# A change to a kernel

A Trainium2 kernel in raw Bass. Each change is traced through the code before it is run; then its result is given, and at the end why.

## The inputs

From the reference program:

~~~python
D_MODEL = 1024
BATCH = 1
SEQ = 512
DEPTH = 1
RET_HEADS = 4
RET_DK = 64
RET_DV = 128
RET_CHUNK = 128
DSA_HEADS = 8
DSA_KV_HEADS = 2
DSA_HD = 64
IDX_HEADS = 8
IDX_HD = 64
TOPK_MAX = 256
Q_BLOCK = 128
N_EXPERTS = 32
TOP_K = 4
D_EXPERT = D_MODEL
SWIGLU_LIMIT = 7.0
SWIGLU_ALPHA = 1.702
MOE_BLOCK = 128
EPS = 1e-6
RET_W = RET_HEADS * RET_DV
DSA_W = DSA_HEADS * DSA_HD
MIX_W = RET_W + DSA_W
IN_SPLITS = (RET_HEADS * RET_DK,
             RET_HEADS * RET_DK,
             RET_W,
             RET_W,
             DSA_HEADS * DSA_HD,
             DSA_KV_HEADS * DSA_HD,
             DSA_KV_HEADS * DSA_HD,
             IDX_HEADS * IDX_HD,
             IDX_HD,
             IDX_HEADS)
IN_COLS = sum(IN_SPLITS)
kernel_name = 'hybrid_retention_dsa_moe_layer'
_drawn_inputs = setup_inputs
def setup_inputs(seed: int = 0) -> dict:
    key = jax.random.key(seed)
    ks = jax.random.split(key, 16)
    f32 = jnp.float32
    def nrm(k, shape, scale):
        return jax.random.normal(k, shape, f32) * scale
    return {
        'x': nrm(ks[0], (BATCH, SEQ, D_MODEL), 1.0),
        'c': nrm(ks[1], (BATCH, D_MODEL), 1.0),
        'ada_w': nrm(ks[2], (DEPTH, D_MODEL, 6 * D_MODEL), 0.5 * D_MODEL ** -0.5),
        'ada_b': nrm(ks[3], (DEPTH, 6 * D_MODEL), 0.02),
        'norm1_g': 1.0 + nrm(ks[4], (DEPTH, D_MODEL), 0.02),
        'w_in': nrm(ks[5], (DEPTH, D_MODEL, IN_COLS), D_MODEL ** -0.5),
        'mix_scale': 1.0 + nrm(ks[6], (DEPTH, MIX_W), 0.02),
        'w_o': nrm(ks[7], (DEPTH, MIX_W, D_MODEL), MIX_W ** -0.5),
        'norm2_g': 1.0 + nrm(ks[8], (DEPTH, D_MODEL), 0.02),
        'router_w': nrm(ks[9], (DEPTH, D_MODEL, N_EXPERTS), D_MODEL ** -0.5),
        'router_b': nrm(ks[10], (DEPTH, N_EXPERTS), 0.01),
        'w_gu': nrm(ks[11], (DEPTH, N_EXPERTS, D_MODEL, 2 * D_EXPERT), D_MODEL ** -0.5),
        'b_gu': nrm(ks[12], (DEPTH, N_EXPERTS, 2 * D_EXPERT), 0.01),
        'w_down': nrm(ks[13], (DEPTH, N_EXPERTS, D_EXPERT, D_MODEL), D_EXPERT ** -0.5),
        'b_down': nrm(ks[14], (DEPTH, N_EXPERTS, D_MODEL), 0.01),
        'final_g': 1.0 + nrm(ks[15], (D_MODEL,), 0.02),
    }
def setup_inputs(seed=0):
    import zlib
    import numpy as np
    out = dict(_drawn_inputs(seed))
    spreads = {}
    factors = {'norm1_g': 3.105,
     'mix_scale': 6.937,
     'norm2_g': 11.527,
     'router_b': 21.462,
     'b_gu': 43.538,
     'b_down': 180.167,
     'final_g': 22.802}
    for name, (base, spread) in spreads.items():
        noise = np.random.default_rng([zlib.crc32(name.encode()), seed]).standard_normal(out[name].shape)
        drawn = base * np.exp(spread * noise) if base else spread * noise
        out[name] = __import__('jax').numpy.asarray(drawn.astype(out[name].dtype))
    for name, factor in factors.items():
        out[name] = (out[name] * factor).astype(out[name].dtype)
    return out
~~~

## The kernel

This version passes the check below. Parts that the changes do not touch are left out, as marked.

~~~python
import math
from contextlib import ExitStack
import numpy as np
import concourse.bass as bass
from concourse import mybir
ALU = mybir.AluOpType
ACT = mybir.ActivationFunctionType
AX = mybir.AxisListType
F32 = mybir.dt.float32
F32R = mybir.dt.float32r
BF16 = mybir.dt.bfloat16
I32 = mybir.dt.int32
U32 = mybir.dt.uint32
P = 128
D = 1024
S = 512
T = S // P
KD = D // P
EPS = 1e-6
RH, RDV = 4, 128
AH, AG, HD = 8, 2, 64
# ... lines 22 to 24 left out
K = 4
# ... lines 26 to 36 left out
SLOT = 2048
SLOTS = 6
SEQUENCE = "A" * 8 + "WWWBBBWBWBBW" + "BWBBW" * 2 + "BBWBWB" + "OOOO"
LOAD_A, LOAD_W, LOAD_B, LOAD_O = [[n for n, m in enumerate(SEQUENCE) if m == which] for which in "AWBO"]
# ... lines 41 to 46 left out
A_VEC = 0
A_HT = A_VEC + 1
# ... lines 49 to 53 left out
A_AK = A_SC + 3 * IH
A_AV = A_AK + 1
A_AQ = A_AV + 1
# ... lines 57 to 74 stand in the diff
RET_FROM = 5
SPLIT_EVERY = 3
H_DVE = 5
def build(nc, x, c, ada_w, ada_b, norm1_g, w_in, mix_scale, w_o, norm2_g, router_w, router_b,
# ... lines 79 to 83 left out
    xn2_dram = nc.dram_tensor("xn2_rows", (S, D), F32, kind="Internal").ap()
    g_dram = nc.dram_tensor("g_rows", (2, D), F32, kind="Internal").ap()
    y_dram = nc.dram_tensor("expert_rows", (S * K, D), F32, kind="Internal").ap()
    ctx = ExitStack()
    with ctx:
        def sb(name, shape, dt=F32):
            return ctx.enter_context(nc.sbuf_tensor(name, shape, dt))
        def sem(name):
            return ctx.enter_context(nc.semaphore(name))
        banks = ctx.enter_context(nc.psum_tensor("bank", [P, 4096], F32))
        bank = [banks[:, 512 * i:512 * i + 512] for i in range(8)]
        ring = sb("ring", [P, SLOTS * SLOT])
        xs = sb("xs", [P, T, D])
        AREA = 18440
        area = sb("area", [P, AREA])
        area_at = nc.sbuf_base - 4 * AREA
        def view(at, *dims):
            n = int(np.prod(dims))
            assert at + n <= AREA, (at, dims)
            v = area[:, at:at + n]
            if len(dims) == 2:
                v = v.rearrange("p (a b) -> p a b", a=dims[0])
            if len(dims) == 3:
                v = v.rearrange("p (a b c) -> p a b c", a=dims[0], b=dims[1])
            return v
        iqT = view(0, 4, S)
        rqT, rkT = view(0, 2, S), view(1024, 2, S)
        ikT = view(2048, S)
        akT = view(2560, S)
# ... lines 113 to 125 stand in the diff
        pr = view(9760, 4, 2, S)
        NEG_AT = [0, 128, 384, 768]
        neg = view(13856, 1280)
        rel = view(15136, 3, S)
# ... lines 130 to 132 left out
        decay = view(15136, RH, S)
        sq = view(17184, 512)
        g_row = view(17408, D)
# ... lines 136 to 153 left out
        ident = sb("ident", [P, P])
        ones = sb("ones", [P, P])
# ... lines 156 to 158 left out
        after = dist[:, P:2 * P]
# ... lines 160 to 165 left out
        vecT = sb("vecT", [P, 72])
        cs = sb("cs", [P, KD])
        csig = sb("csig", [P, KD])
        sc_c = sb("sc_c", [P, KD])
        modA = sb("modA", [P, 16])
        modB = sb("modB", [P, 16])
        a1 = sb("a1", [P, KD])
        a2 = sb("a2", [P, KD])
# ... lines 174 to 201 left out
        e_hi = sb("e_hi", [P, PARTS, SLOT], F32R)
        e_lo_at = [nc.sbuf_base, nc.sbuf_base + 4 * SLOT, area_at, area_at + 4 * SLOT]
        e_lo = [nc.alloc_sbuf_tensor_at(f"e_lo{n}", [P, SLOT], F32R, offset=at) for n, at in enumerate(e_lo_at)]
        act_hi = nc.alloc_sbuf_tensor_at("act_hi", [P, KD, P], F32R, offset=area_at + 4 * 5632)
        act_lo = nc.alloc_sbuf_tensor_at("act_lo", [P, KD, P], F32R, offset=area_at + 4 * 6656)
        with ExitStack() as first:
            h_lo = first.enter_context(nc.sbuf_tensor("h_lo", [P, KD, S], F32R))
            h_hi = first.enter_context(nc.sbuf_tensor("h_hi", [P, KD, S], F32R))
        ring_more = sb("ring_more", [P, 2 * SLOT])
        with ExitStack() as second:
            hT = second.enter_context(nc.sbuf_tensor("hT", [P, KD, S], F32))
# ... lines 213 to 219 stand in the diff
        hot32 = routes[:, 1024:1152].rearrange("p (t e) -> p t e", e=E)
        tabT = routes[:, 1280:1408]
# ... lines 222 to 227 left out
        landed = [sem(f"landed{i}") for i in range(SLOTS)]
        raw_in = [sem(f"raw_in{i}") for i in range(SLOTS)]
# ... lines 230 to 236 stand in the diff
        dve_full, dve_taken = sem("dve_full"), sem("dve_taken")
        dve_step, act_step, pool_step = sem("dve_step"), sem("act_step"), sem("pool_step")
# ... lines 239 to 242 left out
        mod_full = sem("mod_full")
        affine_ready = sem("affine_ready")
        rel_added, rgsig_ready = sem("rel_added"), sem("rgsig_ready")
        decay_raw, decay_ready = sem("decay_raw"), sem("decay_ready")
        g_bias_in, g_stored = sem("g_bias_in"), sem("g_stored")
# ... lines 248 to 278 left out
        def slot(n):
            s = n % SLOTS
            return ring[:, s * SLOT:(s + 1) * SLOT]
# ... lines 282 to 303 left out
        def abank(j):
            return bank[j % 3]
        def hbank(k):
            return bank[1 + k % 7]
        def dbank(j):
            return bank[3] if j == D_RG + T - 1 else bank[4 + j % 3]
        class Opening:
            def __init__(self, i):
                self.i, self.n0 = i, CHUNKS * i
            def at(self, c):
# ... lines 314 to 316 left out
            def landed(self, c):
                s = self.raw_slot(c)
                return raw_in[s], 16 * ((self.n0 + c + 4) // SLOTS + (1 if s >= 4 else 0))
        class Later:
            def __init__(self, i):
                self.i = i
            def at(self, c):
# ... lines 324 to 326 left out
            def landed(self, c):
# ... lines 328 to 336 left out
        def _(sp):
            sp.dma_start(cs[:], c.rearrange("o (p k) -> p (o k)", p=P)).then_inc(small_in, 16)
            sp.dma_start(vec_in[0:48, :], ada_b.rearrange("o (j p) -> (o j) p", p=P)).then_inc(small_in, 16)
            sp.dma_start(vec_in[48:56, :], norm1_g.rearrange("o (j p) -> (o j) p", p=P)).then_inc(small_in, 16)
            sp.dma_start(vec_in[56:64, :], norm2_g.rearrange("o (j p) -> (o j) p", p=P)).then_inc(small_in, 16)
            sp.dma_start(vec_in[64:72, :], mix_scale.rearrange("o (j p) -> (o j) p", p=P)).then_inc(small_in, 16)
            for t in range(T):
                sp.dma_start(xs[:, t, :], x[t * P:(t + 1) * P, :]).then_inc(x_in[t], 16)
            def load(n, dst, src):
                sp.dma_start(dst, src).then_inc(landed[n % SLOTS], 16)
# ... lines 347 to 349 left out
            WIN_COLS = [None, 2304, 2560, 2048, None, None, 0, 256, 1024, 1280, 512, 768]
            def slot_free(n):
                which = SEQUENCE[n]
# ... lines 353 to 360 stand in the diff
                if i == 0:
                    d = wcols(n, 136)
                    sp.dma_start(d[:, :, 0:64], win[:, :, 2816:2880]).then_inc(key_in, 16)
                    sp.dma_start(d[:, :, 64:128], win[:, :, 2816:2880]).then_inc(key_in, 16)
                    load(n, d[:, :, 128:136], win[:, :, 2880:2888])
                elif i in (4, 5):
                    d = wcols(n)
                    for a in range(2):
                        for b in range(2):
                            at = 1536 + PAIRS[2 * (i - 4) + a][b] * HD
                            q = sp.dma_start(d[:, :, (2 * a + b) * HD:(2 * a + b + 1) * HD],
                                             win[:, :, at:at + HD])
                            if (a, b) == (1, 1):
                                q.then_inc(landed[n % SLOTS], 16)
                            else:
                                q.then_inc(query_in[i - 4], 16)
                else:
                    at = WIN_COLS[i]
                    load(n, wcols(n), win[:, :, at:at + 256])
            for n, which in enumerate(SEQUENCE):
                if n >= SLOTS:
                    slot_free(n - SLOTS)
                if which == "A":
                    k = LOAD_A.index(n)
                    load(n, slot(n), ada[:, k, 0:2048])
# ... lines 386 to 392 stand in the diff
                    load(n, slot(n).rearrange("p (k n) -> p k n", k=2), wo[:, 2 * i:2 * i + 2, :])
            def gu_chunk(period, c, e):
                s = period.raw_slot(c)
                sp.dma_start(raw(s), w_gu[e, c * P:(c + 1) * P, :]).then_inc(raw_in[s], 16)
            def down_chunk(period, c, q, e):
                s = period.raw_slot(c)
                src = w_down[e, 2 * q * P:(2 * q + 2) * P, :].rearrange("(p k) n -> p k n", k=2)
                sp.dma_start(raw(s).rearrange("p (k n) -> p k n", k=2), src).then_inc(raw_in[s], 16)
            def raw_free(period, c):
                sp.wait_ge(lo_ready, period.at(c) - (SLOTS - 1))
            def opening(i, e):
                period = Opening(i)
                for c in range(GU):
# ... lines 406 to 412 stand in the diff
                        sp.wait_ge(dve_full, D_["o31"] + 1)
                    gu_chunk(period, c, e)
# ... lines 415 to 431 left out
            sp.wait_ge(tables_ready, 1)
# ... lines 433 to 442 left out
            sp.wait_ge(all_scattered, 1)
# ... lines 444 to 447 left out
            for n in range(2 * T):
                t, cols = n // 2, half_cols(n)
                sp.wait_ge(out_ready, n + 1)
                sp.dma_start(out[t * P:(t + 1) * P, cols], xs[:, t, cols]).then_inc(out_done, 16)
            sp.wait_ge(out_done, 16 * 2 * T)
        @block.gpsimd
        def _(pool):
            steps = [0]
            def done(ins):
                steps[0] += 1
                ins.then_inc(pool_step, 1)
                pool.wait_ge(pool_step, steps[0])
# ... lines 460 to 462 left out
            done(nc.gpsimd.affine_select(out=ident[:], in_=ones[:], compare_op=ALU.is_equal, fill=0.0, base=0,
# ... lines 464 to 466 left out
            done(nc.gpsimd.iota(dist[:], pattern=[[1, S]], base=-384, channel_multiplier=-1,
                                allow_small_or_imprecise_dtypes=True))
            done(nc.gpsimd.iota(tok4[:], pattern=[[P * K, T], [1, K]], base=1, channel_multiplier=K,
                                allow_small_or_imprecise_dtypes=True))
            for b in range(4):
# ... lines 472 to 494 stand in the diff
            for h in range(RH):
                pool.wait_ge(decay_raw, 2 + h)
                nc.gpsimd.affine_select(out=decay[:, h, 0:P], in_=decay[:, h, 0:P], compare_op=ALU.is_ge, fill=0.0,
                                        base=0, pattern=[[1, P]], channel_multiplier=-1).then_inc(decay_ready, 1)
            done(nc.gpsimd.affine_select(out=after, in_=ones[:], compare_op=ALU.is_gt, fill=0.0, base=0,
# ... lines 500 to 502 left out
            done(nc.gpsimd.memset(q_mod, 0.0))
            for off in (-64, -32, 0, 32, 64, 96):
# ... lines 505 to 513 stand in the diff
            pool.wait_ge(values_taken, 4)
            pool.dma_start(rw, router_w.rearrange("(k p) e -> p k e", p=P)).then_inc(router_in, 16)
            pool.dma_start(rb[:], router_b[0].partition_broadcast(P)).then_inc(router_in, 16)
# ... lines 517 to 520 left out
            pool.dma_start(g2_row, g_dram[1].partition_broadcast(P)).then_inc(last_rows_in, 16)
            pool.dma_start(fg_row, final_g.partition_broadcast(P)).then_inc(last_rows_in, 16)
# ... lines 523 to 532 left out
            def choose_bias(sel, at, ready):
                pool.tensor_copy(sel[:], hot96[:, at].broadcast_to((96, P))).then_inc(ready, 1)
# ... lines 535 to 592 left out
        def _(a):
            steps = [0]
            def done(ins):
                steps[0] += 1
                ins.then_inc(act_step, 1)
                a.wait_ge(act_step, steps[0])
            def copy(dst, src, scale=1.0):
                return nc.scalar.activation(dst, src, ACT.Copy, scale=scale)
# ... lines 601 to 603 left out
            nc.scalar.activation(csig[:], cs[:], ACT.Sigmoid).then_inc(csig_ready, 1)
# ... lines 605 to 608 left out
            copy(nmax[:, 0, 0:1], ident[:, 0:1]).then_inc(y_ready, 1)
            nc.scalar.activation(rt[:, 0:T], ss[:, 0:T], ACT.Sqrt, scale=1.0 / D, bias=epsc[:]).then_inc(rms_root, 1)
            a.wait_ge(rms_inv, 1)
            for t in range(T):
                copy(xn[:, t, :], xs[:, t, :], ri[:, t:t + 1]).then_inc(xn_ready, 1)
# ... lines 614 to 630 stand in the diff
                    if h // 2 in (4, 5):
                        a.wait_ge(query_in[h // 2 - 4], 48)
                if h >= AHEAD:
                    a.wait_ge(*half_done(h - AHEAD))
                copy(split_half(w_hi, h), w_half(h)).then_inc(w_hi_ready, 1)
            w_hi_part(0)
            w_hi_part(1)
            a.wait_ge(affine_ready, 1)
            for k in range(KD):
                j = A_HT + k
                a.wait_ge(act_full, j + 1)
                if k < H_DVE:
                    affine(h_hi[:, k, :], hbank(k)[:], a1[:, k:k + 1], modA[:, k:k + 1]).then_inc(act_taken, 1)
                else:
                    affine(h_whole[k], hbank(k)[:], a1[:, k:k + 1], modA[:, k:k + 1]).then_inc(act_taken, 1)
                    a.wait_ge(act_taken, j + 1)
                    copy(h_hi[:, k, :], h_whole[k]).then_inc(h_hi_ready, 1)
            for h in range(2, AHEAD):
                w_hi_part(h)
            def take(j, dst, scale=1.0, src=None):
                a.wait_ge(act_full, j + 1)
                copy(dst, abank(j)[:] if src is None else src, scale).then_inc(act_taken, 1)
# ... lines 653 to 660 left out
            for n in range(3 * IH):
                t = 1 + n // IH
                a.wait_ge(act_full, A_SC + n + 1)
                if n >= 3:
                    a.wait_ge(rel_added, n - 2)
                nc.scalar.activation(rel[:, n % 3, 0:(t + 1) * P], abank(A_SC + n)[:, 0:(t + 1) * P],
                                     ACT.Relu).then_inc(act_taken, 1)
            take(A_AK, akT)
            w_hi_part(10)
            take(A_AV, avT)
            w_hi_part(11)
            for m in range(4):
                if m == 0:
                    a.wait_ge(scales_ready, AH)
                take(QUERY[m], aqT[:, m, :], q_scale[:, m:m + 1])
                w_hi_part(12 + m)
                if m == 0:
                    take(A_VT, av, 1.0, abank(A_VT)[:].rearrange("p (t n) -> p t n", t=T))
# ... lines 679 to 690 stand in the diff
                    a.wait_ge(dve_taken, D_RG + t - 1)
                nc.scalar.activation(rel[:, t % 2, :], dbank(D_RG + t)[:], ACT.Sigmoid).then_inc(rgsig_ready, 1)
            a.wait_ge(rel_added, 3 * IH)
            sigmoid_rg(0)
            sigmoid_rg(1)
# ... lines 696 to 701 stand in the diff
            for h in range(RH):
                nc.scalar.activation(decay[:, h, :], decay[:, RH - 1, :], ACT.Exp,
                                     scale=LOG_G[h]).then_inc(decay_raw, 1)
            for h in range(RH):
                b = bank[3 + 4 * (h % 2)]
                a.wait_ge(ro_full, h + 1)
                for n in range(T):
# ... lines 709 to 714 stand in the diff
                    a.wait_ge(logits_taken, 2 * i + b + 1)
                    p = pr[:, i % 4, b, 0:w]
                    nc.scalar.activation(p, p, ACT.Exp, scale=-1.0, bias=nmax[:, i % 4, b:b + 1],
                                         accum_out=psum_[:, i % 4, b:b + 1]).then_inc(prob_ready, 1)
            def turned(i):
                q, t = divmod(i, T)
# ... lines 721 to 723 left out
                copy(prT[:, 2 * (q % 2), 0:t + 1, t * P:(t + 1) * P],
                     bank[4][:, 0:(t + 1) * P].rearrange("p (m n) -> p m n", n=P)).then_inc(turned_even, 1)
            def values_out(half):
                a.wait_ge(values_full, 2 * half + 2)
                for n in range(2):
                    k = 4 + 2 * n + half
                    copy(hT[:, k, :], bank[6 + n][:], vecT[:, 64 + k:65 + k]).then_inc(values_taken, 1)
            def retention_out(k):
                j = A_MIX + k
                a.wait_ge(act_full, j + 1)
                copy(hT[:, k, :], abank(j)[:], vecT[:, 64 + k:65 + k]).then_inc(act_taken, 1)
# ... lines 735 to 747 left out
            def normal(t):
# ... lines 749 to 753 left out
                copy(xn2[:, t, :], xs[:, t, :], ri[:, t:t + 1]).then_inc(xn2_ready, 1)
            def h2(t):
                for half in range(2):
                    j = A_H2 + 2 * t + half
                    a.wait_ge(act_full, j + 1)
# ... lines 759 to 851 left out
        def _(pe):
            def free(j):
                if j >= 3:
                    pe.wait_ge(act_taken, j - 2)
            def dfree(j):
                if j >= 3 and j != D_RG + T - 1:
                    pe.wait_ge(dve_taken, j - 2)
            def have(n):
                pe.wait_ge(landed[n % SLOTS], 16 * (n // SLOTS + 1))
# ... lines 861 to 874 stand in the diff
                    mm = pe.transpose(hbank(k)[:, t * P:(t + 1) * P], xn[:, t, k * P:(k + 1) * P], ident[:])
                mm.then_inc(act_full, 1)
            def exact(o, left_hi, left_lo, right_hi, right_lo, first, last):
                pe.matmul(o, left_hi, right_hi, start=first, stop=False)
# ... lines 879 to 884 stand in the diff
                for k in range(KD):
                    if h == 0:
                        pe.wait_ge(h_lo_ready, k + 1)
                    mm = exact(abank(j)[0:width, :], wh[:, k, :], wl[:, k, :], h_hi[:, k, :], h_lo[:, k, :],
                               k == 0, k == KD - 1)
                mm.then_inc(act_full, 1)
# ... lines 891 to 895 left out
            pe.wait_ge(act_taken, A_IW + 1)
            for t in range(T):
                mm = pe.transpose(abank(A_IT)[:, t * IH:(t + 1) * IH], iwT[:, t * P:(t + 1) * P], ident[0:IH, 0:IH])
            mm.then_inc(act_full, 1)
            pe.wait_ge(act_taken, A_IQ + 4)
            for n in range(3 * IH):
# ... lines 902 to 905 left out
                pe.matmul(abank(j)[:, 0:(t + 1) * P], iqT[lo:lo + HD, h // 2, t * P:(t + 1) * P],
                          ikT[lo:lo + HD, 0:(t + 1) * P], start=True, stop=True).then_inc(act_full, 1)
# ... lines 908 to 910 left out
            free(A_VT)
            pe.wait_ge(act_taken, A_AV + 1)
            for t in range(T):
                mm = pe.transpose(abank(A_VT)[:, t * P:(t + 1) * P], avT[:, t * P:(t + 1) * P], ident[:])
            mm.then_inc(act_full, 1)
            for m in range(1, 4):
                by_feature(QUERY[m], 8 + m)
            for m in range(2):
# ... lines 919 to 924 stand in the diff
                    kk = slice(k * P, (k + 1) * P)
                    mm = exact(o.rearrange("p (s n) -> p s n", s=2), h_hi[:, k, rows], h_lo[:, k, rows],
# ... lines 927 to 932 stand in the diff
                    if c == 1:
                        mm.then_inc(dve_full, 1)
# ... lines 935 to 956 stand in the diff
                for m in range(T):
                    j = D_RS + h * T + m
                    dfree(j)
                    pe.matmul(dbank(j)[:, 0:RS_W[m]], rkT[lo:lo + HD, h // 2, m * P:(m + 1) * P],
                              rqT[lo:lo + HD, h // 2, m * P:S], start=True, stop=True).then_inc(dve_full, 1)
                b = bank[3 + 4 * (h % 2)]
# ... lines 963 to 969 stand in the diff
                        at = RS_AT[m] + (n - m) * P
                        mm = pe.matmul(b[:, n * P:(n + 1) * P], rs[:, h % 2, at:at + P],
                                       rv[:, m, h * P:(h + 1) * P], start=(m == 0), stop=(m == n))
                mm.then_inc(ro_full, 1)
            def logits(i):
                q, t = divmod(i, T)
# ... lines 976 to 992 left out
            def values(q):
# ... lines 994 to 997 left out
                for m in range(T):
                    for b, h in enumerate(PAIRS[q]):
                        at = HD * (h % 2)
# ... lines 1001 to 1003 left out
            def turn_retention(k):
# ... lines 1005 to 1008 left out
                mm.then_inc(act_full, 1)
            pe.wait_ge(act_taken, A_RV + 2 * T)
            pe.wait_ge(ro_taken, RH)
            pe.wait_ge(dve_taken, D_RS + T * RH)
# ... lines 1013 to 1039 left out
            def turn_rows(t):
                pe.wait_ge(xn2_ready, t + 1)
                for half in range(2):
                    j = A_H2 + 2 * t + half
                    free(j)
                    for q in range(4):
                        at = (4 * half + q) * P
# ... lines 1047 to 1136 left out
            def down(period, c0):
# ... lines 1138 to 1145 left out
                for n in range(DN):
                    c = c0 + n
                    pe.wait_ge(lo_ready, period.at(c) + 1)
                    for k in range(2):
                        kk = 2 * n + k
# ... lines 1151 to 1209 left out
        def _(v):
            steps = [0]
            def done(ins):
                steps[0] += 1
                ins.then_inc(dve_step, 1)
# ... lines 1215 to 1250 stand in the diff
            for k in range(KD):
                if k < H_DVE:
                    v.wait_ge(act_taken, A_HT + k + 1)
                    ts(h_whole[k], hbank(k)[:], a1[:, k:k + 1], modA[:, k:k + 1], ALU.mult,
                       ALU.add).then_inc(h_copied, 1)
# ... lines 1256 to 1258 left out
                tt(h_lo[:, k, :], h_whole[k], h_hi[:, k, :].bitcast(F32), ALU.subtract).then_inc(h_lo_ready, 1)
            for h in range(2, 10):
                w_lo_part(h)
            for n in range(3 * IH):
# ... lines 1263 to 1265 left out
                v.wait_ge(act_taken, A_SC + n + 1)
                stt(out=o, in0=rel[:, n % 3, 0:w], scalar=iw[:, t, h:h + 1],
                    in1=future[:, S - w:S] if h == 0 else o, op0=ALU.mult, op1=ALU.add).then_inc(rel_added, 1)
                v.wait_ge(rel_added, n + 1)
            def lo(period, c):
                v.wait_ge(hi_ready, period.at(c) + 1)
                tt(e_lo[c % PARTS][:], raw(period.raw_slot(c)), e_hi[:, c % PARTS, :].bitcast(F32),
                   ALU.subtract).then_inc(lo_ready, 1)
            def x_rest(i):
                for half in range(2):
                    v.wait_ge(xhi_ready, i * 2 + (half + 1))
                    at = slice(4 * half, 4 * half + 4)
                    tt(x_lo[:, at, :], xgT[:, at, :], x_hi[:, at, :].bitcast(F32), ALU.subtract).then_inc(xlo_ready, 1)
            def act_rest(i):
                for half in range(2):
                    v.wait_ge(ahi_ready, i * 2 + (half - 1))
                    at = slice(4 * half, 4 * half + 4)
                    tt(act_lo[:, at, :], bank[6 + half].rearrange("p (k n) -> p k n", k=4),
                       act_hi[:, at, :].bitcast(F32), ALU.subtract).then_inc(alo_ready, 1)
            for t in range(1, T):
                w = (t + 1) * P
                o = score[:, SC_AT[t]:SC_AT[t] + w]
                for r in range(N_SEL // 8):
                    h, rest = divmod((t - 1) * (N_SEL // 8) + r, SPLIT_EVERY)
                    if rest == 1 and h + 10 < W_HALVES:
                        w_lo_part(h + 10)
                    cur = o if r == 0 else work[:, 0:w]
                    done(nc.vector.max(mx8[:], cur))
# ... lines 1294 to 1315 stand in the diff
                    v.wait_ge(ro_full, h - 1)
                for m in range(T):
                    j = D_RS + h * T + m
                    v.wait_ge(dve_full, j + 1)
                    tt(rs[:, h % 2, RS_AT[m]:RS_AT[m] + RS_W[m]], dbank(j)[:, 0:RS_W[m]],
                       decay[:, h, 0:RS_W[m]], ALU.mult).then_inc(dve_taken, 1)
            def biased(i):
                q, t = divmod(i, T)
# ... lines 1324 to 1333 left out
            def normalised(i):
# ... lines 1335 to 1338 left out
                for b in range(2):
                    p = pr[:, i % 4, b, 0:w]
                    ts(p, p, pinv[:, i % 4, b:b + 1], None, ALU.mult).then_inc(norm_ready, 1)
            def turned(i):
                q, t = divmod(i, T)
                v.wait_ge(turned_full, 2 * i + 2)
                if q >= 2:
                    v.wait_ge(values_full, q - 1)
# ... lines 1347 to 1352 stand in the diff
                    biased(i)
                if i == RET_FROM:
                    v.wait_ge(ro_summed, 1)
                    done(nc.vector.reciprocal(ri[:], rt[:]))
                for r in range(2 * (i - RET_FROM), 2 * (i - RET_FROM) + 2):
                    if 0 <= r < T * RH:
                        o = rgs[:, r // RH, (r % RH) * P:(r % RH + 1) * P]
                        stt(out=o, in0=ro[:, r // RH, r % RH, :], scalar=ri[:, r:r + 1], in1=o,
                            op0=ALU.mult, op1=ALU.mult).then_inc(ret_ready, 1)
# ... lines 1362 to 1366 left out
            def residual(t, q):
                j = D_[f"o{t}{q}"]
                o = xs[:, t, q * 512:(q + 1) * 512]
                v.wait_ge(dve_full, j + 1)
                tt(tmp, dbank(j)[:], g_row[:, q * 512:(q + 1) * 512], ALU.mult).then_inc(dve_taken, 1)
                v.wait_ge(dve_taken, j + 1)
                tt(o, o, tmp, ALU.add).then_inc(x2_ready, 1)
# ... lines 1374 to 1377 left out
            def choose(t):
                j = D_[f"l{t}"]
                v.wait_ge(dve_full, j + 1)
                tt(lgt[:, t, :], dbank(j)[:, 0:E], rb[:], ALU.add).then_inc(dve_taken, 1)
                v.wait_ge(dve_taken, j + 1)
# ... lines 1383 to 1388 left out
                nc.vector.tensor_reduce(hot32[:, t, :], o.rearrange("p k e -> p e k"), AX.X,
                                        ALU.add).then_inc(hot_ready, 1)
            def place(t):
                c4 = slice(t * K, (t + 1) * K)
                j = D_[f"c{t}"]
                v.wait_ge(dve_full, j + 1)
# ... lines 1395 to 1408 left out
                at = (t % 2) * K
# ... lines 1410 to 1567 left out
~~~

## The check

Each version is built for the chip and then run in the instruction-level simulator with its race detector on. The run must end, and the outputs must be finite and agree with the reference within bounds. A version can fail by a data race, a semaphore race, a deadlock, NaN or inf, wrong values, a read of memory that it has not written, or a refusal by the build. The simulator fills memory that was never written with NaN and refuses most reads of bytes that still belong to an earlier tile. The race detector takes semaphore waits and drains, with what follows from them, as order. Queue order serves between TensorE's matmuls and transposes, except in the row-tile case below; on another engine it does not order a compute instruction's write after an earlier compute instruction's read, whatever the distance. It also counts as data races, when nothing orders them, two engines on one PSUM bank and 32-partition quadrant, reads included; two matmuls from different row tiles of one tiling mode into one bank and quadrant; and two Pool instructions in which different Q7 cores both read or both write the same 16 partitions, the cores being counted from each operand's start partition. A wait on an engine's compute instruction covers its earlier compute instructions. Most reads of SBUF or PSUM bytes last written under another tensor's name are refused, padding included.

## Change 1, to the kernel above

~~~diff
--- before.py
+++ after.py
@@ -57,18 +57,18 @@
 A_VT = A_AQ + 1
 A_RQ = A_VT + 4
 A_RK = A_RQ + 2
-A_RV = A_RK + 2
-A_MIX = A_RV + 2 * T
+A_M0 = A_RK + 2
+A_RV = A_M0 + 1
+A_M1 = A_RV + 2 * T
+A_MIX = A_M1 + 1
 A_H2 = A_MIX + RH
 D_RG = 0
-D_GROW = D_RG + T
-D_RS = D_GROW + 4
+D_RS = D_RG + T
 D_WO = D_RS + T * RH
 AFTER_MIX = [f"o{t}{q}" for t in range(T - 1) for q in range(2)] + ["l0", "o30", "c0", "l1", "o31"]
 AFTER_MIX += ["c1", "l2", "l3", "c2", "c3"]
 D_ = {name: D_WO + n for n, name in enumerate(AFTER_MIX)}
 W_HALVES = 24
-B_POOL = [n for n in range(2 * KD) if n % 2 or n >= 12]
 PAIRS = [(q, 4 + (q ^ 1)) for q in range(4)]
 STEPS = 4 * T
 TURN_LAG, VALUE_LAG = 3, 5
@@ -113,13 +113,13 @@
         aqT = view(3072, 4, S)
         rv = view(5120, T, 512)
         rgs = view(7168, T, 512)
+        g_bias, mrow, g_vals = view(9760, S), view(12320, 2, S), view(13344, S)
         av = view(9216, T, 128)
         iw = view(9728, T, IH)
         iwT = view(16672, S)[0:IH, :]
         avT = view(7168, S)
         xn = view(3072, T, D)
         h_whole = [view(0 if k < 4 else 7168, 4, S)[:, k % 4, :] for k in range(KD)]
-        acc = view(9760, 4096)
         RS_W = [S - P * m for m in range(T)]
         RS_AT = [sum(RS_W[:m]) for m in range(T)]
         rs = view(9760, 2, sum(RS_W))
@@ -213,7 +213,6 @@
             ro = hT[:, 0:4, :].rearrange("p t (h e) -> p t h e", h=RH)
         x_hi = sb("x_hi", [P, KD, P], F32R)
         x_lo = sb("x_lo", [P, KD, P], F32R)
-        g_vals, g_bias = ring[0:1, 4 * SLOT:5 * SLOT], ring[0:1, 5 * SLOT:6 * SLOT]
         routes = sb("routes", [P, 1736])
         hot = routes[:, 0:512].rearrange("p (n e) -> p n e", e=E)
         hotC = routes[:, 512:640].rearrange("p (n e) -> p n e", e=E)
@@ -230,7 +229,8 @@
         hi_ready, lo_ready, chunk_used = sem("hi_ready"), sem("lo_ready"), sem("chunk_used")
         xhi_ready, xlo_ready = sem("xhi_ready"), sem("xlo_ready")
         ada_used = sem("ada_used")
-        rest_scaled, rest_used = sem("rest_scaled"), [sem("rest_used_even"), sem("rest_used_odd")]
+        silu_ready, rest_used, mrow_ready = sem("silu_ready"), sem("rest_used"), sem("mrow_ready")
+        g_ready = sem("g_ready")
         w_hi_ready, w_lo_ready, rg_half = sem("w_hi_ready"), sem("w_lo_ready"), sem("rg_half")
         wo_used = sem("wo_used")
         act_full, act_taken = sem("act_full"), sem("act_taken")
@@ -353,8 +353,7 @@
                 if which == "A":
                     sp.wait_ge(ada_used, LOAD_A.index(n) + 1)
                 elif which == "B":
-                    k, half = divmod(LOAD_B.index(n), 2)
-                    sp.wait_ge(rest_used[half], k + 1)
+                    sp.wait_ge(rest_used, LOAD_B.index(n) + 1)
                 elif which == "W":
                     sp.wait_ge(w_lo_ready, 2 * LOAD_W.index(n) + 2)
             def w_in_load(i, n):
@@ -386,7 +385,7 @@
                 elif which == "W":
                     w_in_load(LOAD_W.index(n), n)
                 elif which == "B":
-                    k, half = divmod(LOAD_B.index(n), 2)
+                    half, k = divmod(LOAD_B.index(n), KD)
                     load(n, slot(n), ada[:, k, 2048 * (half + 1):2048 * (half + 2)])
                 else:
                     i = LOAD_O.index(n)
@@ -406,7 +405,7 @@
                     if i > 0 or c >= SLOTS:
                         raw_free(period, c)
                     elif c == 0:
-                        sp.wait_ge(g_stored, 16)
+                        sp.wait_ge(rest_used, 2 * KD)
                     elif 2 <= c < 5:
                         sp.wait_ge(wo_used, c - 1)
                     elif c == 5:
@@ -472,23 +471,15 @@
                 done(nc.gpsimd.iota(eid[32 * b:32 * b + 32, :], pattern=[[0, 1]], base=0, channel_multiplier=1,
                                     allow_small_or_imprecise_dtypes=True))
             nc.gpsimd.memset(flag[0:32, :], 0.0).then_inc(consts_ready, 1)
-            done(nc.gpsimd.memset(acc[:, 2048:4096], 0.0))
             for m, pair in enumerate(PAIRS):
                 for b, h in enumerate(pair):
                     nc.gpsimd.memset(q_scale[HD * b:HD * b + HD, m:m + 1],
                                      HD ** -0.5 / SLOPE[h]).then_inc(scales_ready, 1)
                     pool.wait_ge(scales_ready, 2 * m + b + 1)
-            for i, n in enumerate(B_POOL):
-                k, half = n // 2, n % 2
-                o = acc[:, 2048 * half:2048 * half + 2048]
-                pool.wait_ge(rest_scaled, i + 1)
-                if k > 0:
-                    pool.wait_ge(rest_used[half], k)
-                nc.gpsimd.tensor_tensor(o, slot(LOAD_B[n]), o, ALU.add).then_inc(rest_used[half], 1)
-            pool.wait_ge(rest_used[0], KD)
-            pool.wait_ge(rest_used[1], KD)
-            pool.dma_start(g_bias[:, 0:D], ada_b[0:1, 2 * D:3 * D]).then_inc(g_bias_in, 16)
-            pool.dma_start(g_bias[:, D:2 * D], ada_b[0:1, 5 * D:6 * D]).then_inc(g_bias_in, 16)
+            for g in range(4):
+                at = (2 * D, 2 * D + 512, 5 * D, 5 * D + 512)[g]
+                pool.dma_start(g_bias[32 * g:32 * g + 32, :],
+                               ada_b[0, at:at + 512].partition_broadcast(32)).then_inc(g_bias_in, 16)
             pool.wait_ge(dve_taken, D_RG + T)
             nc.gpsimd.iota(decay[:, RH - 1, :], pattern=[[1, S]], base=0, channel_multiplier=-1,
                            allow_small_or_imprecise_dtypes=True).then_inc(decay_raw, 1)
@@ -505,9 +496,11 @@
                 done(nc.gpsimd.affine_select(out=q_mod, in_=q_mod, compare_op=ALU.not_equal, fill=1.0,
                                              base=off, pattern=[[1, 96]], channel_multiplier=-1))
             nc.gpsimd.memset(flag[0:32, :], 0.0).then_inc(late_consts, 1)
-            pool.wait_ge(dve_taken, D_GROW + 4)
-            pool.dma_start(g_dram.rearrange("(o a) d -> o (a d)", o=1), g_vals).then_inc(g_stored, 16)
-            pool.wait_ge(g_stored, 16)
+            pool.wait_ge(g_ready, 2)
+            for g in range(4):
+                pool.dma_start(g_dram[g // 2:g // 2 + 1, (g % 2) * 512:(g % 2) * 512 + 512],
+                               g_vals[32 * g:32 * g + 1, :]).then_inc(g_stored, 16)
+            pool.wait_ge(g_stored, 64)
             pool.wait_ge(ro_taken, RH)
             pool.dma_start(g_row, g_dram[0].partition_broadcast(P)).then_inc(g1_in, 16)
             pool.wait_ge(act_taken, A_MIX + RH)
@@ -614,17 +607,9 @@
             j = A_VEC
             a.wait_ge(act_full, j + 1)
             copy(vecT[:], abank(j)[:, 0:72]).then_inc(act_taken, 1)
-            def rest_scale(low, high):
-                for n in B_POOL:
-                    k, r = n // 2, LOAD_B[n]
-                    if low < r < high:
-                        a.wait_ge(landed[r % SLOTS], 16 * (r // SLOTS + 1))
-                        copy(slot(r), slot(r), sc_c[:, k:k + 1]).then_inc(rest_scaled, 1)
             def w_hi_part(h):
                 n = LOAD_W[h // 2]
                 if h % 2 == 0:
-                    if h > 0:
-                        rest_scale(LOAD_W[h // 2 - 1], n)
                     a.wait_ge(landed[n % SLOTS], 16 * (n // SLOTS + 1))
                     if h == 0:
                         a.wait_ge(key_in, 32)
@@ -679,12 +664,20 @@
             for m in range(2):
                 take(A_RQ + m, rqT[:, m, :])
                 w_hi_part(16 + m)
+            def rows_out_of_bank(half):
+                a.wait_ge(rest_used, KD * (half + 1))
+                copy(mrow[:, half, :], bank[7][:]).then_inc(mrow_ready, 1)
+            def turned_rows(half):
+                j = (A_M0, A_M1)[half]
+                src = abank(j).rearrange("p (j g r) -> p g j r", j=4, r=32)[:, 2 - 2 * half:4 - 2 * half, :, 0]
+                take(j, modB[:, 8 * half:8 * half + 8].rearrange("p (g j) -> p g j", g=2), 1.0, src)
+            rows_out_of_bank(0)
             for m in range(2):
                 take(A_RK + m, rkT[:, m, :], HD ** -0.5)
                 w_hi_part(18 + m)
+            turned_rows(0)
             for h in range(20, W_HALVES):
                 w_hi_part(h)
-            rest_scale(LOAD_W[-1], len(SEQUENCE))
             def sigmoid_rg(t):
                 a.wait_ge(dve_full, D_RG + t + 1)
                 if t >= 2:
@@ -696,6 +689,7 @@
             for c in range(2):
                 for t in range(T):
                     take(A_RV + c * T + t, rv[:, t, 256 * c:256 * c + 256], 1.0, abank(A_RV + c * T + t)[:, 0:256])
+            rows_out_of_bank(1)
             sigmoid_rg(2)
             sigmoid_rg(3)
             a.wait_ge(decay_raw, 1)
@@ -709,6 +703,8 @@
                     done(nc.scalar.activation(sq[:, 0:P], b[:, n * P:(n + 1) * P], ACT.Square,
                                               accum_out=ss[:, n * RH + h:n * RH + h + 1]))
                 copy(ro[:, :, h, :], b[:].rearrange("p (t e) -> p t e", t=T)).then_inc(ro_taken, 1)
+                if h == 0:
+                    turned_rows(1)
             def probs(i):
                 w = (i % T + 1) * P
                 for b in range(2):
@@ -861,14 +857,38 @@
             pe.wait_ge(consts_ready, 1)
             pe.wait_ge(small_in, 16 * 5)
             pe.transpose(abank(A_VEC)[:, 0:72], vec_in, ident[0:72, 0:72]).then_inc(act_full, 1)
+            def mod_rows(b, n, k, used):
+                have(n)
+                for g in range(4):
+                    mm = pe.matmul(b[32 * g:32 * g + 32, :], sc_c[:, k:k + 1].broadcast_to((P, 32)),
+                                   slot(n)[:, 512 * g:512 * g + 512], start=(k == 0), stop=(k == KD - 1))
+                mm.then_inc(used, 1)
+                return mm
+            def rest_rows(low, high):
+                for i, n in enumerate(LOAD_B):
+                    if low < n < high:
+                        if i == KD:
+                            pe.wait_ge(mrow_ready, 2)
+                        mod_rows(bank[7], n, i % KD, rest_used)
+            def rest_turned(half):
+                j = (A_M0, A_M1)[half]
+                pe.wait_ge(mrow_ready, 2 + half)
+                free(j)
+                for q in range(4):
+                    mm = pe.transpose(abank(j)[:, q * P:(q + 1) * P], mrow[:, half, q * P:(q + 1) * P], ident[:])
+                mm.then_inc(act_full, 1)
+            pe.wait_ge(act_taken, A_VEC + 1)
+            pe.wait_ge(silu_ready, 1)
+            for k in range(KD // 2):
+                mod_rows(bank[0], LOAD_A[k], k, ada_used)
             pe.wait_ge(xn_ready, T)
             for k in range(KD):
                 if k == KD - 1:
-                    pe.wait_ge(act_taken, A_VEC + 1)
-                    pe.wait_ge(ada_used, KD)
-                    for m in range(16):
-                        mm = pe.matmul(bank[0][:, m:m + 1], acc[:, m * P:(m + 1) * P], ones[:, 0:1], start=True,
-                                       stop=True)
+                    for kk in range(KD // 2, KD):
+                        mod_rows(bank[0], LOAD_A[kk], kk, ada_used)
+                    pe.wait_ge(mrow_ready, 1)
+                    for q in range(4):
+                        mm = pe.transpose(bank[0][:, q * P:(q + 1) * P], mrow[:, 0, q * P:(q + 1) * P], ident[:])
                     mm.then_inc(mod_full, 1)
                     pe.wait_ge(h_copied, 1)
                 for t in range(T):
@@ -879,6 +899,8 @@
                 pe.matmul(o, left_hi, right_lo, start=False, stop=False)
                 return pe.matmul(o, left_lo, right_hi, start=False, stop=last)
             def by_feature(j, h, width=P):
+                if h % 2 == 0 and h > 0:
+                    rest_rows(LOAD_W[h // 2 - 1], LOAD_W[h // 2])
                 pe.wait_ge(w_lo_ready, h + 1)
                 free(j)
                 wh, wl = split_half(w_hi, h), split_half(w_lo, h)
@@ -919,6 +941,7 @@
                 by_feature(A_RQ + m, 12 + m)
             for m in range(2):
                 by_feature(A_RK + m, 14 + m)
+            rest_turned(0)
             def by_token(o, h, t):
                 pair, rows = slice(h % AHEAD, h % AHEAD + 2), slice(t * P, (t + 1) * P)
                 for k in range(KD):
@@ -927,6 +950,7 @@
                                w_hi[:, pair, kk], w_lo[:, pair, kk], k == 0, k == KD - 1)
                 return mm
             for c in range(2):
+                rest_rows(LOAD_W[7 + c], LOAD_W[8 + c])
                 pe.wait_ge(w_lo_ready, 16 + 2 * c + 2)
                 for t in range(T):
                     mm = by_token(dbank(D_RG + t)[:, 256 * c:256 * c + 256], 16 + 2 * c, t)
@@ -935,22 +959,13 @@
                 if c == 0:
                     mm.then_inc(rg_half, 1)
             for c in range(2):
+                rest_rows(LOAD_W[9 + c], LOAD_W[10 + c])
                 pe.wait_ge(w_lo_ready, 20 + 2 * c + 2)
                 for t in range(T):
                     j = A_RV + c * T + t
                     free(j)
                     by_token(abank(j)[:, 0:256], 20 + 2 * c, t).then_inc(act_full, 1)
-            pe.wait_ge(rest_used[0], KD)
-            pe.wait_ge(rest_used[1], KD)
-            for m in range(16):
-                mm = pe.matmul(bank[7][:, m:m + 1], acc[:, 1024 + m * P:1024 + (m + 1) * P], ones[:, 0:1],
-                               start=True, stop=True)
-            mm.then_inc(mod_full, 1)
-            for n, at in enumerate((0, 512, 3072, 3584)):
-                j = D_GROW + n
-                dfree(j)
-                pe.matmul(dbank(j)[0:1, :], ones[:, 0:1], acc[:, at:at + 512], start=True,
-                          stop=True).then_inc(dve_full, 1)
+            rest_rows(LOAD_W[-1], len(SEQUENCE))
             pe.wait_ge(act_taken, A_RV + 2 * T)
             for h in range(RH):
                 lo = HD * (h % 2)
@@ -963,7 +978,7 @@
                 if h >= 2:
                     pe.wait_ge(ro_taken, h - 1)
                 elif h == 1:
-                    pe.wait_ge(affine_ready, 2)
+                    rest_turned(1)
                 pe.wait_ge(dve_taken, D_RS + h * T + T)
                 for n in range(T):
                     for m in range(n + 1):
@@ -1215,36 +1230,22 @@
                 v.wait_ge(dve_step, steps[0])
             tt, ts, stt = nc.vector.tensor_tensor, nc.vector.tensor_scalar, nc.vector.scalar_tensor_tensor
             v.wait_ge(csig_ready, 1)
-            done(tt(sc_c[:], cs[:], csig[:], ALU.mult))
+            tt(sc_c[:], cs[:], csig[:], ALU.mult).then_inc(silu_ready, 1)
             v.wait_ge(rms_root, 1)
             nc.vector.reciprocal(ri[:, 0:T], rt[:, 0:T]).then_inc(rms_inv, 1)
-            def modulate(n, at, k, used):
-                v.wait_ge(landed[n % SLOTS], 16 * (n // SLOTS + 1))
-                o = acc[:, at:at + 2048]
-                if k == 0:
-                    ins = ts(o, slot(n), sc_c[:, k:k + 1], None, ALU.mult)
-                else:
-                    ins = stt(out=o, in0=slot(n), scalar=sc_c[:, k:k + 1], in1=o, op0=ALU.mult, op1=ALU.add)
-                ins.then_inc(used, 1)
-            def rest_sum(low, high):
-                for k in range(KD):
-                    if low < LOAD_B[2 * k] < high and 2 * k not in B_POOL:
-                        modulate(LOAD_B[2 * k], 0, k, rest_used[0])
-                        v.wait_ge(rest_used[0], k + 1)
             def w_lo_part(h):
-                if h % 2 == 0 and h > 0:
-                    rest_sum(LOAD_W[h // 2 - 1], LOAD_W[h // 2])
                 v.wait_ge(w_hi_ready, h + 1)
                 tt(split_half(w_lo, h), w_half(h), split_half(w_hi, h).bitcast(F32),
                    ALU.subtract).then_inc(w_lo_ready, 1)
-            for k in range(KD):
-                modulate(LOAD_A[k], 0, k, ada_used)
-                v.wait_ge(ada_used, k + 1)
             w_lo_part(0)
             w_lo_part(1)
+            v.wait_ge(ada_used, KD)
+            nc.vector.tensor_copy(mrow[:, 0, :], bank[0][:]).then_inc(mrow_ready, 1)
             v.wait_ge(act_taken, A_VEC + 1)
             v.wait_ge(mod_full, 1)
-            done(tt(modA[:], bank[0][:, 0:16], vecT[:, 0:16], ALU.add))
+            done(tt(modA[:].rearrange("p (g j) -> p g j", g=4),
+                    bank[0].rearrange("p (j g r) -> p g j r", j=4, r=32)[:, :, :, 0],
+                    vecT[:, 0:16].rearrange("p (g j) -> p g j", g=4), ALU.add))
             stt(out=a1[:], in0=modA[:, 8:16], scalar=1.0, in1=vecT[:, 48:56], op0=ALU.add,
                 op1=ALU.mult).then_inc(affine_ready, 1)
             v.wait_ge(affine_ready, 1)
@@ -1294,22 +1295,17 @@
                     done(nc.vector.match_replace(work[:, 0:w], mx8[:], cur, TAKEN))
                 done(ts(work[:, 0:w], work[:, 0:w], -2.0e38, UNSEEN, ALU.is_ge, ALU.mult))
                 done(tt(neg[:, NEG_AT[t]:NEG_AT[t] + w], work[:, 0:w], dist[:, S - w:S], ALU.add))
-            rest_sum(LOAD_W[-1], len(SEQUENCE))
             done(ts(work[:, 0:P], future[:, 384:512], 0.0, UNSEEN, ALU.is_lt, ALU.mult))
             done(tt(neg[:, 0:P], work[:, 0:P], dist[:, 384:512], ALU.add))
             for t in range(T):
                 v.wait_ge(rgsig_ready, t + 1)
                 tt(rgs[:, t, :], dbank(D_RG + t)[:], rel[:, t % 2, :], ALU.mult).then_inc(dve_taken, 1)
-            v.wait_ge(mod_full, 2)
-            done(tt(modB[:], bank[7][:, 0:16], vecT[:, 24:40], ALU.add))
-            stt(out=a2[:], in0=modB[:, 8:16], scalar=1.0, in1=vecT[:, 56:64], op0=ALU.add,
-                op1=ALU.mult).then_inc(affine_ready, 1)
-            v.wait_ge(g_bias_in, 32)
-            for n in range(4):
-                j = D_GROW + n
-                v.wait_ge(dve_full, j + 1)
-                tt(g_vals[:, n * 512:(n + 1) * 512], dbank(j)[0:1, :], g_bias[:, n * 512:(n + 1) * 512],
-                   ALU.add).then_inc(dve_taken, 1)
+            v.wait_ge(g_bias_in, 64)
+            v.wait_ge(mrow_ready, 3)
+            for half in range(2):
+                at = slice(64 * half, 64 * half + 64)
+                tt(g_vals[at, :], mrow[at, half, :], g_bias[at, :], ALU.add).then_inc(g_ready, 1)
+            v.wait_ge(g_ready, 2)
             v.wait_ge(decay_ready, RH)
             for h in range(RH):
                 if h >= 2:
@@ -1347,6 +1343,11 @@
                 nc.vector.tensor_copy(prT[:, 2 * (q % 2) + 1, 0:t + 1, t * P:(t + 1) * P],
                                       bank[5][:, 0:(t + 1) * P].rearrange("p (m n) -> p m n",
                                                                           n=P)).then_inc(turned_odd, 1)
+            v.wait_ge(act_taken, A_M1 + 1)
+            done(tt(modB[:], modB[:], vecT[:, 24:40], ALU.add))
+            stt(out=a2[:], in0=modB[:, 8:16], scalar=1.0, in1=vecT[:, 56:64], op0=ALU.add,
+                op1=ALU.mult).then_inc(affine_ready, 1)
+            v.wait_ge(g_stored, 64)
             v.wait_ge(ro_full, RH)
             for i in range(STEPS + TURN_LAG):
                 if i < STEPS:
~~~

### Trace

1. The hunks in order.
- Constants: A_M0 and A_M1 added; D_GROW and B_POOL removed.
- Views: g_bias, mrow, g_vals replace acc in the area.
- g_vals and g_bias leave the ring.
- Semaphores silu_ready, rest_used (now one), mrow_ready, g_ready.
- SP: the free wait for B loads; B load order becomes half-major; first expert chunk waits `rest_used, 2 * KD`.
- Pool: accumulation removed, four g_bias DMAs, four g_vals stores.
- ACT: rest_scale removed; rows_out_of_bank and turned_rows added.
- PE: mod_rows, rest_rows, rest_turned on banks 0, 7 and abank.
- DVE: modulate removed; mrow copy, modA, g_vals and modB changed.

2. Load schedule. A is 0-7. W is 8,9,10,14,16,19,21,24,26,29,32,34. B is 11,12,13,15,17,18,20,22,23,25,27,28,30,31,33,35. PE consumes B at h=6 (11-13), h=8 (15), h=10 (17,18), h=12 (20), h=14 (22,23), rg c=0 (25), rg c=1 (27,28), rv c=0 (30,31), rv c=1 (33), tail (35). All 16 are used once, in order. The free wait `LOAD_B.index(n) + 1` matches PE's count.

3. Can slots deadlock? Load 8 waits ada_used 3, supplied by PE's first four A chunks; loads 6 and 7 wait 1 and 2. PE's k=4..7 chunks need only loads 4-7. ACT's w_hi_part(10) needs load 19, which needs rest_used 3, done at h=6 before A_AK is full. w_hi_part(12) needs load 21 and rest_used 4, done at h=8 before QUERY[0]. w_hi_part(14) needs load 24 and rest_used 6, done at h=10. w_hi_part(16) needs load 26 and rest_used 7, done at h=12. w_hi_part(18) needs 29 and rest_used 9, done at h=14. w_hi_part(20) has load 31 ahead of it, needing rest_used 10 at rg c=0; w_hi_part(22) needs rest_used 12 at rg c=1, issued before that pass's own w_lo wait. No cycle there.

4. At h=14 PE issues load 22 (i=7, rest_used 8), then waits mrow_ready 2 for i=8. ACT reaches rows_out_of_bank(0) after A_RQ+1 and w_hi_part(17), which need load 26, already released by step 3. It sees rest_used 8, copies bank 7 and increments. Closed. The second half copies at rest_used 16, after the RV takes, and PE's tail needs only load 35, behind w_lo_ready 20.

5. mrow_ready has two incrementers. DVE gives 1 after ada_used 8. ACT's 2 needs rest_used 8, issued by PE long after its wait for 1. The 3 is ACT's and follows rest_used 16. No wait can be met by the wrong increment. mrow row 0 is rewritten by ACT after PE's transposes, since rest_used comes from later PE instructions.

6. Bank 0: PE writes after act_taken A_VEC+1; DVE copies after ada_used 8; PE transposes after mrow_ready 1; DVE reads after mod_full. PE then waits h_copied 1, which follows modA in DVE, before any later bank 0 writer. Bank 7: hbank(6) is read by ACT alone and act_taken A_IQ+4 passed before h=6. At ro h=1 the old affine_ready wait is gone, but rest_turned(1) waits mrow_ready 3, which follows the bank 7 copy.

7. Are the start flags safe? mod_rows writes 32g..32g+32 with start at k=0. The Trainium skill's PSUM page confines the clear to the bank and the written quadrants, so four groups in one bank are independent. Each output is 512 fp32, one bank. The operands are fp32 SBUF, K=128, one row tile; column starts 0/32/64/96 are legal by the TensorE page. A zero-step stationary is a plain element step.

8. Values. Group g holds columns 512g to 512g+511, repeated over 32 partitions. The transpose puts column 512g+128j+p at free j*128+32g. modA[4g+j] reads exactly that; the views agree in (g, j) order. Half 0 is columns 2048-4095: g 0,1 are gate 1, g 2,3 are shift 2. turned_rows(0) takes g 2:4 into modB[0:8]. Half 1 takes g 0:2 (scale 2) into modB[8:16]. The bias vecT 24:40 starts at column 3072, right. g_vals rows 0-63 use mrow half 0 (gate 1), rows 64-127 use half 1 g 2,3 (gate 2); g_bias offsets 2D, 2D+512, 5D, 5D+512 match, and so does g_dram[g // 2].

9. Area overlaps. g_bias 9760-10272, mrow 12320-13344, g_vals 13344-13856, all inside old acc. rs is 9760-12320, so it overwrites only g_bias; DVE waits g_ready 2 first. pr is 9760-13856: DVE waits act_taken A_M1+1 (PE's read of mrow finished) and g_stored 64 (DMA read of g_vals finished) before any step i. g_bias is complete at g_bias_in 64, four DMAs of 16. Closed.

10. A count: RV takes end at act_taken A_M1. PE transposes A_M1 at h=1; ACT takes it after ro_taken 1. PE issues it before its h=1 ro matmuls, behind RS work fed by DVE, which does not need A_M1 until later. ro_taken RH covers ACT's read before logits. D count: D_RS=4; dfree(4) wants dve_taken 2 and bank 5's last user is j=1; j=5 wants 3, bank 6; j=6 wants 4, bank 4. All closed.

11. Expert opening. The wait rest_used 16 follows PE's w_lo_ready 24 wait, so it covers slot 4 (load 34) as well as slot 5 (load 35). g_vals no longer sits in the ring, so g_stored is not needed there.

12. The shift also moves later banks: D_WO goes from 24 to 20, so o00 lands in bank 6 instead of 4; A_MIX moves by 2. Bank 6 was last read by values_out. PE's waits before o00 and before turn_retention are in left-out lines. The projection consumes hT rows that values_out writes, so a values_taken wait must exist, but its place is not printed. This stays unverified.

13. Removed waits: DVE no longer waits its sc_c write, and no shown DVE instruction reads sc_c; PE waits silu_ready. Pool's decay iota still waits dve_taken 4. Its store waits g_ready 2, given before DVE waits decay_ready, so no cycle with g_stored.

14. Forecast: no printed line yields a fault. The riskiest new access is pr overwriting mrow and g_vals, closed by the act_taken A_M1+1 and g_stored 64 waits. The residue is a bank race from rotated numbering in step 12.

Verdict before the run: it passes the check (chance of passing: 77 in 100).

### Result

The version passed the check. It also gave the right result on a Trainium2 chip.

## Why change 1 passed

A near version failed with a data race:

~~~text
RaceCondition: Single-core race (core 0)
WRITE(area) without proper synchronization with prior op READ(area) which is DVE instruction #175, but this WRITE is only synchronized with DVE instructions through #174.
Prior Instruction I-4690 : DVE TensorTensor wait:S[mrow_ready]>=3 out=[dt.float32@area_set+13344:[[18440, 64], [1, 512]]] in=[dt.float32@area_set+12320:[[18440, 64], [1, 512]], dt.float32@area_set+9760:[[18440, 64], [1, 512]]] op=AluOpType.add  update:S[g_ready]++1
[cut]
~~~

From that version to this one:

~~~diff
--- before.py
+++ after.py
@@ -1306,4 +1306,5 @@
                 at = slice(64 * half, 64 * half + 64)
                 tt(g_vals[at, :], mrow[at, half, :], g_bias[at, :], ALU.add).then_inc(g_ready, 1)
+            v.wait_ge(g_ready, 2)
             v.wait_ge(decay_ready, RH)
             for h in range(RH):
~~~

The place that could most easily break is `g_bias`. `view(9760, S)` covers 9760 to 10271 of `area`, and `rs = view(9760, 2, sum(RS_W))` covers 9760 to 12319. The first score product (h=0, m=0) has `RS_W[0]` = 512 columns, so it overwrites exactly the bias that both `g_vals` adds read.

Both sides are DVE work. The message and the stated check give the rule: outside TensorE, queue order does not order a compute instruction's write after an earlier compute instruction's read.

The kept line is `v.wait_ge(g_ready, 2)` ahead of `v.wait_ge(decay_ready, RH)`. Each add increments `g_ready` on completion, so 2 covers both reads. `decay_ready` cannot replace it: Pool increments it after waiting `decay_raw` and, earlier, `dve_taken` at `D_RG + T`, which the two adds do not increment, and before it reaches its own `g_ready` wait.

The near version lacks just that line. Its message names I-4690, which reads `area_set+9760` and writes `area_set+13344` from partition 0, so it is the half-0 add. The write is synchronized only through DVE #174, one short of #175. The writing instruction is cut from the message; likely it is that first `rs` product. The later `pr` writes are held by `v.wait_ge(g_stored, 64)`, which follows Pool's `g_ready` wait.

The trace in hindsight. The forecast was right. Step 9 decided it: it set `rs` at 9760-12320 over `g_bias` and named the `g_ready` 2 wait, the one line the near version lacks.



Step 12 rested on left-out lines. The bank rotation is real (`D_WO` goes from 24 to 20, bank 4 to bank 6), and the pass settles in the simulator that it makes no reported race; the closing wait stays unprinted. Step 11 also leaned on `raw_slot`, whose body is left out, though the printed `landed` formula fits slot 4 for the first chunk.

To carry over. When a small buffer is laid over scratch that the same vector engine writes next, compare the two ranges and find a completion wait on the last reader. A semaphore from another engine counts only if its chain follows that reader.
